# A change to a kernel

A Trainium2 kernel in Tile. Each change is traced through the code before it is run; then its result is given, and at the end why.

## The inputs

From the reference program:

~~~python
D_MODEL = 1024
BATCH = 1
SEQ = 512
DEPTH = 1
GRID_W = 64
CTX_LEN = 256
HEAD_DIM = 64
ATTN_HEADS = 8
ATTN_KV_HEADS = 2
GQA_GROUP = ATTN_HEADS // ATTN_KV_HEADS
RET_HEADS = 8
ATTN_WIDTH = ATTN_HEADS * HEAD_DIM
KV_WIDTH = ATTN_KV_HEADS * HEAD_DIM
RET_WIDTH = RET_HEADS * HEAD_DIM
MIX_WIDTH = ATTN_WIDTH + RET_WIDTH
IN_PROJ_WIDTH = ATTN_WIDTH + 2 * KV_WIDTH + 4 * RET_WIDTH
SPLITS = (ATTN_WIDTH, ATTN_WIDTH + KV_WIDTH, ATTN_WIDTH + 2 * KV_WIDTH,
          ATTN_WIDTH + 2 * KV_WIDTH + RET_WIDTH, ATTN_WIDTH + 2 * KV_WIDTH + 2 * RET_WIDTH,
          ATTN_WIDTH + 2 * KV_WIDTH + 3 * RET_WIDTH)
FFN_HIDDEN = -(-8 * D_MODEL // (3 * 256)) * 256
N_MOD = 6
QBLOCK = 128
RET_CHUNK = 128
ROPE_BASE = 10000.0
ATTN_SCALE = HEAD_DIM ** -0.5
EPS = 1e-6
N_MIXERS = 2
N_HY_LAYERS = (DEPTH + N_MIXERS - 1) // N_MIXERS
N_ML_LAYERS = DEPTH // N_MIXERS
SHORT_W = 3
HY_EMB_BANDS = 16
HY_EMB_DIM = 1 + 2 * HY_EMB_BANDS
HY_FILTER_WIDTH = 64
ML_HEADS = 4
def setup_inputs(seed=0):
    out = dict(first_inputs(seed))
    for name, value in second_inputs(seed + 1).items():
        if name != "x":
            out[name + "_2"] = value
    return out
def setup_inputs(seed=0):
    import zlib
    import numpy as np
    out = dict(_drawn_inputs(seed))
    spreads = {}
    factors = {'g_post_mix': 3.685,
     'g_pre_ffn': 2.929,
     'g_post_ffn': 3.753,
     'q_norm_g': 8.0,
     'k_norm_g': 8.0,
     'mod_b_2': 3.708,
     'norm_g_2': 8.0,
     'final_g_2': 19.845,
     'hy_b_in_2': 8.0,
     'hy_sc_b_2': 8.0,
     'hy_f_b1_2': 8.0,
     'hy_f_b2_2': 8.0,
     'hy_f_b3_2': 7.363,
     'hy_freq_2': 8.0,
     'hy_b_out_2': 200.0,
     'ffn_conv_b_2': 58.98}
    for name, (base, spread) in spreads.items():
        noise = np.random.default_rng([zlib.crc32(name.encode()), seed]).standard_normal(out[name].shape)
        drawn = base * np.exp(spread * noise) if base else spread * noise
        out[name] = jnp.asarray(drawn.astype(out[name].dtype))
    for name, factor in factors.items():
        out[name] = (out[name] * factor).astype(out[name].dtype)
    return out
~~~

## The kernel

This version passes the check below. Parts that the changes do not touch are left out, as marked.

~~~python
import math
from contextlib import ExitStack
import numpy as np
import concourse.bass as bass
from concourse import mybir
from concourse.masks import make_identity
F32 = mybir.dt.float32
F32R = mybir.dt.float32r
AF = mybir.ActivationFunctionType
ALU = mybir.AluOpType
AX = mybir.AxisListType
PSUM = bass.MemoryType.PSUM
DRAM = bass.MemoryType.DRAM
D = 1024
N = 512
NCTX = 256
KD = 8
FH = 2816
EPS = 1e-6
C1 = 6.28125
C2 = 2.0 * math.pi - C1
MAGIC = 12582912.0
PI_LO = 3.1415925
NT4 = 28
NQ = 3
POS = (0, 1)
LOG = (1, 3)
NFR = 5
FOFF = 0
NF1 = 55 - 12
FH_ = 4
NT2 = 12
PARTS1 = ((0, 6), (6, 11))
PARTS2 = ((0, 6), (6, 11))
def build(ctx, tc, d):
    nc = tc.nc
    V, A, G, PE = nc.vector, nc.scalar, nc.gpsimd, nc.tensor
    uid = [0]
    def nm(s):
        uid[0] += 1
        return f"{s}_{uid[0]}"
    const = ctx.enter_context(tc.tile_pool(name="const", bufs=1))
    tmp = ctx.enter_context(tc.tile_pool(name="tmp", bufs=2))
    dram = ctx.enter_context(tc.tile_pool(name="dram", bufs=1, space=DRAM))
    psp = ctx.enter_context(tc.tile_pool(name="psp", bufs=2, space=PSUM))
    def t4(shape, dt=F32):
        return tmp.tile(shape, dt, tag="t4", name=nm("t4"), bufs=NT4)
    def t2(shape, dt=F32):
        return tmp.tile(shape, dt, tag="t2", name=nm("t2"), bufs=NT2)
    def sm(shape, dt=F32):
        return tmp.tile(shape, dt, tag="sm", name=nm("sm"), bufs=12)
    def pa2():
        return psp.tile([128, 2, 512], F32, tag="pa", name=nm("pa"), bufs=2)
    def pb():
        return psp.tile([128, 512], F32, tag="pb", name=nm("pb"), bufs=3)
    def pg():
        return psp.tile([128, 512], F32, tag="pg", name=nm("pg"), bufs=1)
    def f(ap):
        return ap.bitcast(F32)
    def split(hi, lo, src, eng=V):
        A.activation(hi, src, AF.Copy)
        eng.tensor_tensor(lo, src, f(hi), op=ALU.subtract)
    def wload(view, shape, own=True):
        raw = tmp.tile(shape, F32, tag="raw", name=nm("raw"), bufs=4)
        nc.sync.dma_start(out=raw, in_=view)
        if own:
            hi = tmp.tile(shape, F32R, tag="hi", name=nm("hi"), bufs=4)
            lo = tmp.tile(shape, F32R, tag="lo", name=nm("lo"), bufs=4)
        else:
            hi, lo = t4(shape, F32R), t4(shape, F32R)
        split(hi, lo, raw)
        return hi, lo
    def mm3(ps, pairs, start=True, stop=True):
        ops = ([(a, c) for a, b, c, e in pairs] + [(a, e) for a, b, c, e in pairs]
               + [(b, c) for a, b, c, e in pairs])
        for i, (l, r) in enumerate(ops):
            PE.matmul(ps, l, r, start=start and i == 0, stop=stop and i == len(ops) - 1)
    def bcl(a, n):
        return a.rearrange("p (m o) -> p m o", o=1).to_broadcast([a.shape[0], a.shape[1], n])
    def hchunks(n):
        his, los = [], []
        for _ in range(n):
            a = t4([128, 2, 512], F32R)
            his.append(a[:, 0])
            los.append(a[:, 1])
        return his, los
    ident = const.tile([128, 128], F32, name="ident")
    make_identity(nc, ident)
    mhalf = const.tile([128, 8], F32, name="mhalf")
    G.memset(mhalf, -0.5)
    def rstd(out, ms):
        G.tensor_scalar(out, ms, 1.0, EPS, op0=ALU.mult, op1=ALU.add)
        G.tensor_tensor(out, out, mhalf[:, :out.shape[-1]], op=ALU.pow)
    tabs = {}
    def load_tabs(i0, i1):
        raws = {}
        for i in range(i0, i1):
            raws[i] = t2([128, 4, 128])
            nc.sync.dma_start(out=raws[i], in_=d["k_tab"][:, 4 * i:4 * i + 4])
        return raws
    def split_tabs(raws):
        for i, raw in raws.items():
            hl = t4([128, 2, 4, 128], F32R)
            split(hl[:, 0], hl[:, 1], raw)
            tabs[i] = hl
    def tb(i):
        return tabs[i // 4][:, 0, i % 4], tabs[i // 4][:, 1, i % 4]
    def load_tok(src, eng=None):
        t = t4([128, 1024])
        (eng or nc.sync).dma_start(out=t, in_=src)
        return t
    vrows = t2([128, 4, 128])
    nc.sync.dma_start(out=vrows, in_=d["p_rows"].rearrange("(b p) e -> p b e", p=128))
    cols = const.tile([128, 512], F32, name="cols")
# ... lines 115 to 118 left out
    def col(key, i=0, w=1):
        return cols[:, _ROWS[key] + i:_ROWS[key] + i + w]
# ... lines 121 to 123 left out
    sel12 = const.tile([12, 12, 32], F32, name="sel12")
    V.tensor_copy(sel12, ident[:12, :12].rearrange("p (a o) -> p a o", o=1).to_broadcast([12, 12, 32]))
    cm = const.tile([128, 2, 8, 32], F32, name="cm")
    V.memset(cm, 0.0)
    csl = const.tile([128, 24], F32, name="csl")
# ... lines 129 to 132 left out
    modc = const.tile([128, 2, 48], F32, name="modc")
    modcc = const.tile([128, 16], F32, name="modcc")
    msave = dram.tile([2, 12, 512], F32, name="msave")
    def fr(shape):
        return tmp.tile(shape, F32, tag="fr", name=nm("fr"), bufs=NFR)
    def mod_round(blk, r):
        w = d["w_mod"] if blk == 0 else d["mod_w_2"]
        ps = pg()
        for h in range(2):
            for k in range(8):
# ... lines 143 to 147 left out
                else:
                    n = 8 * h + k
                    raw = t4([128, 1024]) if n > 11 else tmp.tile([128, 1024], F32, tag=("raw", "hi", "lo")[n % 3],
# ... lines 151 to 157 left out
                if k == 7:
                    if h == 0:
                        br = fr([12, 512])
                        nc.sync.dma_start(out=br, in_=d["b_mod"] if blk == 0 else d["mod_b_2"])
                    for g in range(4):
                        PE.matmul(ps[32 * g:32 * g + 32, 256 * h:256 * h + 256], sel12[:, 4 * r + 2 * h + g // 2],
# ... lines 164 to 168 left out
        V.tensor_copy(ms, ps)
        pt = pg()
        for q in range(4):
            PE.transpose(pt[:, 128 * q:128 * q + 128], ms[:, 128 * q:128 * q + 128], ident)
        yield
        src = pt.rearrange("p (h q g e) -> p h g q e", h=2, q=2, g=4)
        def put(dst, j):
            for h in range(2):
                V.tensor_copy(dst[:, 8 * h:8 * h + 8].rearrange("p (g q) -> p g q", g=4), src[:, h, :, :, j])
# ... lines 178 to 185 left out
    def make_gate(blk, i, gpost):
        dst = t4([128, 1024])
        src = msave[blk, 2 * i:2 * i + 2].rearrange("a e -> (a e)")
        nc.sync.dma_start(out=dst, in_=src.partition_broadcast(128))
        if gpost is not None:
            G.tensor_tensor(dst, dst, gpost, op=ALU.mult)
        return dst
    scol = const.tile([128, 5, 8], F32, name="scol")
    def make_scale(i, sc, gk, g0=0):
        V.scalar_tensor_tensor(scol[:, i], sc, 1.0, col(gk, g0, 8), op0=ALU.add, op1=ALU.mult)
    wor = []
    def load_wor(ch2):
        t = t4([128, 2, 512])
        for h in range(2):
            src = d["hy_f_wout_2"].rearrange("k (w n) -> k w n", w=2)[:, :, 512 * ch2:512 * ch2 + 512]
            nc.sync.dma_start(out=t[64 * h:64 * h + 64], in_=src)
        wor.append(t)
# ... lines 203 to 205 left out
    negt = const.tile([128, 4], F32, name="negt")
# ... lines 207 to 218 left out
    fbt = fpar[:, 192:196]
    hcur = None
    for l in range(3):
        ps = pb()[:, 0:256]
        for h in range(2):
            p = slice(64 * h, 64 * h + 64)
            if l == 0:
                q = slice(64 * h, 64 * h + 33)
                PE.matmul(ps[p], fpar[q, 0:64], fpar[q, 196 + 256 * h:452 + 256 * h], start=True, stop=True,
                          tile_position=(64 * h, 64 * h))
            else:
                PE.matmul(ps[p], fpar[p, 64 * l:64 * l + 64], hcur[p], start=True, stop=True,
                          tile_position=(64 * h, 64 * h))
# ... lines 232 to 234 left out
        V.tensor_scalar(kq, u, 1.0 / (2.0 * math.pi), MAGIC, op0=ALU.mult, op1=ALU.add)
        V.tensor_scalar(kq, kq, MAGIC, None, op0=ALU.subtract)
        for cst in (C1, C2):
            V.scalar_tensor_tensor(u, kq, -cst, u, op0=ALU.mult, op1=ALU.add)
# ... lines 239 to 242 left out
    hrd = t2([128, 256], F32R)
    A.activation(hrd, hcur, AF.Copy)
    for h in range(2):
        p = slice(64 * h, 64 * h + 64)
        o = slice(256 * h, 256 * h + 256)
        A.activation(hst[0:64, o], hrd[p].bitcast(F32), AF.Copy)
        V.tensor_tensor(hst[64:128, o], hcur[p], f(hrd[p]), op=ALU.subtract)
    kspec = dram.tile([128, 4, 4, 2, 256], F32, name="kspec")
    ones = const.tile([128, 32], F32, name="ones")
    V.memset(ones, 1.0)
    FC = [0, 1, 2, 3]
    FCN = {2: 4, 3: 5}
    FS = [6, 7, 8, 9]
    FSN = {2: 10, 3: 11}
    def fwd_terms(part, name):
        base, neg = (FC, FCN) if part == 0 else (FS, FSN)
        r0 = 0 if name[0] == "P" else 1
        r1 = r0 + 2
        return [(base[r0], r0), (neg[r1] if name[1:] else base[r1], r1)]
    sinv = const.tile([128, 8], F32, name="sinv")
    f_ab, f_in = {}, {}
    def two():
        ps = pa2()
        return ps[:, 0], ps[:, 1]
    def filter_in(q):
        src = wor[q // 2][:, :, 256 * (q % 2):256 * (q % 2) + 256]
        pm = t2([128, 2, 256])
        for i, op in enumerate((ALU.add, ALU.subtract)):
            G.tensor_tensor(pm[:, i], src[:, 0], src[:, 1], op=op)
        wo = t4([128, 2, 2, 256], F32R)
        split(wo[:, 0], wo[:, 1], pm)
        win_ = t4([128, 4, 256])
        for r in range(4):
            A.activation(win_[:, r], delta[:, 256 * q:256 * q + 256], AF.Exp, scale=negt[:, r:r + 1])
        f_in[q] = wo, win_
    def filter_taps(q, bank):
        wo, win_ = f_in.pop(q)
        hvs, ab, avs = [], [], []
        for r in range(4):
            ps = bank()
            for l in range(2):
                PE.matmul(ps, hst[:, 128 * r:128 * r + 128], wo[:, l].rearrange("p w e -> p (w e)"),
                          start=l == 0, stop=l == 1)
            hv = t2([128, 2, 256])
            V.tensor_tensor(hv, ps.rearrange("p (w e) -> p w e", w=2),
                            win_[:, r:r + 1].to_broadcast([128, 2, 256]), op=ALU.mult)
            if r == 0:
                h0 = t2([1, 256])
                V.tensor_tensor(h0, hv[0:1, 0], hv[0:1, 1], op=ALU.add)
                V.tensor_scalar(hv[0:1], h0.rearrange("p (o e) -> p o e", o=1).to_broadcast([1, 2, 256]), 0.5, None,
                                op0=ALU.mult)
            hvs.append(hv)
        for r in range(4):
            hl = t4([128, 2, 2, 256], F32R)
            split(hl[:, 0], hl[:, 1], hvs[r], G if r in LOG else V)
            ab.append(hl)
        for r in range(4):
            av_ = t2([128, 2, 256])
            A.activation(av_, hvs[r], AF.Abs)
            V.tensor_tensor(av_[:, 0], av_[:, 0], av_[:, 1], op=ALU.max)
            avs.append(av_)
        ps = bank()
        for c in range(2):
            for r in range(4):
                PE.matmul(ps[:, 32 * c:32 * c + 32], avs[r][:, 0, 128 * c:128 * c + 128], ones, start=r == 0, stop=r == 3)
        V.reciprocal(sinv[:, 2 * q:2 * q + 2], ps[:, 0:64:32])
        f_ab[q] = ab
    def filter_dft(q, banks):
        ab = f_ab.pop(q)
        kb = [t4([128, 2, 2, 256]) for _ in range(2)]
        def tr(ps, part, tpart, name):
            mm3(ps, [(tb(ti)[0], tb(ti)[1], ab[r][:, 0, part], ab[r][:, 1, part]) for ti, r in fwd_terms(tpart, name)])
        for i, (pn_, qn_) in enumerate((("P", "Q"), ("P'", "Q'"))):
            pp, pq_ = banks() if banks else (None, pg())
            for part in range(2):
                tr(pq_[:, 256 * part:256 * part + 256], part, part if i == 0 else 1 - part, qn_)
            qs_ = t2([128, 512])
            if i == 0:
                A.activation(qs_, pq_, AF.Copy)
            else:
                A.activation(qs_[:, 0:256], pq_[:, 0:256], AF.Copy)
                A.activation(qs_[:, 256:512], pq_[:, 256:512], AF.Copy, scale=-1.0)
            pp = pp if banks else pg()
            for part in range(2):
                tr(pp[:, 256 * part:256 * part + 256], part, part, pn_)
            for n, op in enumerate((ALU.add, ALU.subtract)):
                V.tensor_tensor(kb[n][:, i].rearrange("p a e -> p (a e)"), pp, qs_, op=op)
        for n in range(2):
            nc.sync.dma_start(out=kspec[:, q, 2 * n:2 * n + 2], in_=kb[n])
    for _ in first:
        pass
    make_scale(0, modc[:, 0, 8:16], "g_pre_mix")
    make_scale(1, modcc[:, 8:16], "g_pre_mix")
    def fillers():
        yield from mod_round(0, 1)
        yield from mod_round(0, 2)
        make_scale(2, modc[:, 0, 32:40], "g_pre_ffn")
        yield from mod_round(1, 0)
        make_scale(3, modc[:, 1, 8:16], "norm_g", 0)
        yield
        for r in range(1, 3):
            yield from mod_round(1, r)
        make_scale(4, modc[:, 1, 32:40], "norm_g", 8)
        yield
    filler = fillers()
    def fill(n=1):
        with tc.high_priority(offset=-FOFF):
            for _ in range(n):
                next(filler, None)
    class NormT:
        def __init__(self, scale, bias, hi, lo):
            self.scale, self.bias, self.hi, self.lo, self.xh = scale, bias, hi, lo, {}
        def tile(self, t, src, keep=True):
            ss = sm([128, 2])
            xn = t4([128, 1024]) if keep else src
            junk = tmp.tile([128, 1024], F32, tag="junk", name=nm("junk"), bufs=1)
            A.activation(junk, src, AF.Square, scale=1.0 / 32, accum_out=ss[:, 0:1])
            rstd(ss[:, 1:2], ss[:, 0:1])
            V.tensor_scalar(xn, src, ss[:, 1:2], None, op0=ALU.mult)
            self.xh[t] = xn
        def pair(self, t, alt=False):
            scale, bias = self.scale, self.bias
            o = slice(128 * (t - 1), 128 * (t - 1) + 256)
            for c0 in range(0, 8, 2):
                ps = pg() if alt and c0 % 4 == 2 else pb()
                for c in range(c0, c0 + 2):
                    for u in range(2):
                        p0 = 256 * (c - c0) + 128 * u
                        PE.transpose(ps[:, p0:p0 + 128], self.xh[t - 1 + u][:, 128 * c:128 * c + 128], ident)
                hf = t2([128, 512])
                for c in range(c0, c0 + 2):
                    pc = ps[:, 256 * (c - c0):256 * (c - c0) + 256]
                    hc = hf[:, 256 * (c - c0):256 * (c - c0) + 256]
                    A.activation(self.hi[c][:, o], pc, AF.Identity, bias=bias[:, c:c + 1], scale=scale[:, c:c + 1])
                    V.tensor_scalar(hc, pc, scale[:, c:c + 1], bias[:, c:c + 1], op0=ALU.mult, op1=ALU.add)
                    eng = G if c0 % 4 == 2 else V
                    eng.tensor_tensor(self.lo[c][:, o], hc, f(self.hi[c][:, o]), op=ALU.subtract)
    c_hi, c_lo = [], []
    for _ in range(4):
        t = t4([128, 2, 2, 256], F32R)
        c_hi += [t[:, 0, i] for i in range(2)]
        c_lo += [t[:, 1, i] for i in range(2)]
    split_tabs(raws)
    filter_in(0)
    for q in range(NQ + 1):
        if q < NQ - 1:
            filter_in(q + 1)
        if q < NQ:
            filter_taps(q, pb)
        if q > 0:
            filter_dft(q - 1, two)
    ntc = NormT(scol[:, 1], modcc[:, 0:8], c_hi, c_lo)
    for t in range(2):
        ntc.tile(t, tok_in["ctx", t], keep=False)
    h_hi, h_lo = hchunks(8)
    nt = NormT(scol[:, 0], modc[:, 0, 0:8], h_hi, h_lo)
    for t in range(4):
        nt.tile(t, tok_in["x", t], keep=False)
    ntc.pair(1)
    nt.pair(1)
    nt.pair(3)
    rope = t2([128, 2, 4, 64])
    nc.sync.dma_start(out=rope, in_=d["k_rope"])
    pbc = const.tile([128, 144], F32, name="pbc")
    nc.sync.dma_start(out=pbc, in_=d["p_bcast"].partition_broadcast(128))
    qkg = pbc[:, 0:128].rearrange("p (a e) -> p a e", a=2)
    ropeg = t4([128, 2, 2, 4, 64])
    for s in range(2):
        for e in range(2):
            G.tensor_tensor(ropeg[:, s, e], rope[:, e],
                            qkg[:, s].rearrange("p (o e) -> p o e", o=1).to_broadcast([128, 4, 64]), op=ALU.mult)
            if s == 0:
                G.tensor_scalar(ropeg[:, s, e], ropeg[:, s, e], 0.125, 0.0, op0=ALU.mult, op1=ALU.add)
    rpos = const.tile([128, 4], F32, name="rpos")
    nc.sync.dma_start(out=rpos, in_=d["k_rpos"])
    lg = const.tile([128, 2, 8], F32, name="lg")
    A.activation(lg, pbc[:, 128:144].rearrange("p (a e) -> p a e", a=2), AF.Exp)
    V.tensor_scalar(lg, lg, -1.0, None, op0=ALU.mult)
    qdec = const.tile([128, 8, 2], F32, name="qdec")
    kdec = const.tile([128, 8, 2], F32, name="kdec")
    for i in range(2):
        A.activation(qdec[:, :, i], lg[:, i], AF.Exp, scale=rpos[:, i:i + 1])
        A.activation(kdec[:, :, i], lg[:, i], AF.Exp, scale=rpos[:, 2 + i:3 + i])
    V.tensor_scalar(kdec, kdec, 0.125, None, op0=ALU.mult)
    cdec = const.tile([128, 8], F32, name="cdec")
    for i in range(2):
        s = slice(64 * i, 64 * i + 64)
        A.activation(cdec[s], lg[s, i], AF.Exp, scale=128.0)
    dm = t2([128, 4, 128])
    nc.sync.dma_start(out=dm, in_=d["k_dist"])
    mask = t4([128, 8, 128])
    for h in range(8):
        mt = t2([128, 2, 128])
        for i in range(2):
            A.activation(mt[:, i], dm[:, i], AF.Exp, scale=lg[:, i, h:h + 1])
        G.tensor_tensor(mt, mt, dm[:, 2:4], op=ALU.mult)
        G.tensor_tensor(mask[:, h], mt[:, 0], mt[:, 1], op=ALU.add)
    win = d["w_in"].rearrange("(k p) n -> p k n", p=128)
    def proj(c0, w, toks):
        out = {}
        big = [pa2(), pa2()]
        for t in toks:
            out[t] = pb() if t in ("c0", "c1") else big[t // 2][:, t % 2]
        ks = 1024 // w
        for k0 in range(0, 8, ks):
            wh, wl = wload(win[:, k0:k0 + ks, c0:c0 + w], [128, ks, w])
            for t in toks:
                xh, xl, u = (c_hi, c_lo, int(t[1])) if t in ("c0", "c1") else (h_hi, h_lo, t)
                s = slice(128 * u, 128 * u + 128)
                mm3(out[t][:, :w], [(xh[k0 + k][:, s], xl[k0 + k][:, s], wh[:, k], wl[:, k]) for k in range(ks)],
                    start=k0 == 0, stop=k0 + ks == 8)
        return out
    def stage(ps, w):
        st_ = [t4([128, 2, w]) for _ in range(2)]
        for t in ORD:
            A.activation(st_[t // 2][:, t % 2], ps[t][:, :w], AF.Copy)
        for t in range(4):
            ps[t] = st_[t // 2][:, t % 2]
    ORD = (0, 3, 1, 2)
    def rope_apply(out, src, cosb, sinb, nh):
        s3 = src.rearrange("p (h e) -> p h e", h=nh)
        bc = lambda a: a.rearrange("p (o e) -> p o e", o=1).to_broadcast([128, nh, 64])
        a = t2([128, nh, 64])
        b = t2([128, nh, 64])
        V.tensor_tensor(a, s3, bc(cosb), op=ALU.mult)
        V.tensor_tensor(b, s3, bc(sinb), op=ALU.mult)
        G.tensor_tensor(out[:, :, 0:32], a[:, :, 0:32], b[:, :, 32:64], op=ALU.subtract)
        G.tensor_tensor(out[:, :, 32:64], b[:, :, 0:32], a[:, :, 32:64], op=ALU.add)
    def T4(dst, src_of, eng=None):
        pt = pb()
        for c in range(4):
            PE.transpose(pt[:, 128 * c:128 * c + 128], src_of(c), ident)
        A.activation(dst, pt.rearrange("p (c e) -> p c e", c=4), AF.Copy)
    ALLT = ["c0", "c1", 0, 1, 2, 3]
    vr = [t4([128, 2, 512]) for _ in range(2)]
    vrc = t4([128, 2, 512])
    vch = lambda k: vrc[:, int(k[1])] if k in ("c0", "c1") else vr[k // 2][:, k % 2]
    pv = proj(1792, 512, ALLT)
    for t in ALLT:
        A.activation(vch(t), pv[t], AF.Copy)
    def filter_small(q):
        filter_in(q)
        filter_taps(q, pg)
        filter_dft(q, None)
    def later(p):
        for q in range(NQ, 4):
            if POS[q - 4] == p:
                filter_small(q)
    later(0)
    kT = [t4([128, 4, 256]) for _ in range(2)]
    st = [t4([128, 2, 512]) for _ in range(2)]
    stn = lambda n: st[n // 2][:, n % 2]
    pk = proj(1280, 512, ["c0", "c1", 0, 3, 1, 2])
    stage(pk, 512)
    later(1)
    kfb = {}
    cur = [None]
    def state_step(s, cf, cb):
        ps = pb()
        for h in range(8):
            for i, c in ((0, cf), (1, cb)):
                PE.matmul(ps[64 * i:64 * i + 64, 64 * h:64 * h + 64], kfb[c][:, h, i], vch(c)[:, 64 * h:64 * h + 64],
                          start=True, stop=True, tile_position=(0, 64 * i))
        if s == 0:
            cur[0] = t2([128, 512])
            V.tensor_copy(cur[0], ps)
            return
        dec = t2([128, 512])
        V.tensor_tensor(dec.rearrange("p (h e) -> p h e", h=8), cur[0].rearrange("p (h e) -> p h e", h=8),
                        bcl(cdec, 64), op=ALU.mult)
        if s < 4:
            cur[0] = t2([128, 512])
            V.tensor_tensor(cur[0], dec, ps, op=ALU.add)
            A.activation(stn(s - 1)[0:64], cur[0][0:64], AF.Copy)
            A.activation(stn(4 - s)[64:128], cur[0][64:128], AF.Copy)
        else:
            V.tensor_tensor(stn(3)[0:64], dec[0:64], ps[0:64], op=ALU.add)
            V.tensor_tensor(stn(0)[64:128], dec[64:128], ps[64:128], op=ALU.add)
    for ta, tb_, steps in (("c0", "c1", (0, 1)), (0, 3, (2,)), (1, 2, (3, 4))):
        for t in (ta, tb_):
            ps = pk[t]
            kfb[t] = t4([128, 8, 2, 64])
            if t in ("c0", "c1"):
                for i in range(2):
                    V.tensor_tensor(kfb[t][:, :, i], ps.rearrange("p (h e) -> p h e", h=8), bcl(kdec[:, :, i], 64), op=ALU.mult)
            else:
                kn = t2([128, 8, 64])
                rope_apply(kn, ps, rope[:, 0, t], rope[:, 1, t], 8)
                for i in range(2):
                    (V, G)[i].tensor_tensor(kfb[t][:, :, i], kn, bcl(kdec[:, :, i], 64), op=ALU.mult)
                T4(kT[t // 2][:, :, 128 * (t % 2):128 * (t % 2) + 128],
                   lambda c: kn[:, 2 * c:2 * c + 2].rearrange("p h e -> p (h e)"))
        for i, s in enumerate(steps):
            state_step(s, ta if i == 0 else tb_, tb_ if i == 0 else ta)
    later(2)
    pq = proj(768, 512, [0, 1, 2, 3])
    stage(pq, 512)
    later(3)
    qn, qT, qfT = {}, {}, {}
    for t in range(4):
        qn_ = t2([128, 8, 64])
        rope_apply(qn_, pq[t], rope[:, 0, t], rope[:, 1, t], 8)
        qT[t] = t2([128, 4, 128])
        T4(qT[t], lambda c: qn_[:, 2 * c:2 * c + 2].rearrange("p h e -> p (h e)"))
        qfb = t4([128, 8, 2, 64])
        for i in range(2):
            (V, G)[i].tensor_tensor(qfb[:, :, i], qn_, bcl(qdec[:, :, i], 64), op=ALU.mult)
        qfT[t] = t4([128, 8, 128])
        for hh in range(2):
            T4(qfT[t][:, 4 * hh:4 * hh + 4], lambda c: qfb[:, 4 * hh + c].rearrange("p i e -> p (i e)"))
    later(4)
    rhl = [t4([128, 2, 4, 128], F32R) for _ in range(4)]
    r_hi = [lambda t, c=c: rhl[t][:, 0, c] for c in range(4)]
    r_lo = [lambda t, c=c: rhl[t][:, 1, c] for c in range(4)]
    ams, ocs = {}, {}
    def r_score(t):
        am = t4([128, 8, 128])
        pts = [pb(), pb()]
        for c in range(4):
            for hh in range(2):
                p0 = 64 * hh
                PE.matmul(pts[hh][:, 128 * c:128 * c + 128], kT[t // 2][p0:p0 + 64, c, 128 * (t % 2):128 * (t % 2) + 128],
                          qT[t][p0:p0 + 64, c], start=True, stop=True, tile_position=(p0, 0))
        for hh in range(2):
            V.tensor_tensor(am[:, hh:8:2], pts[hh].rearrange("p (c e) -> p c e", c=4), mask[:, hh:8:2], op=ALU.mult)
        ams[t] = am
    def r_out(t):
        po = pb()
        for h in range(8):
            s = slice(64 * h, 64 * h + 64)
            PE.matmul(po[:, s], ams[t][:, h], vr[t // 2][:, t % 2, s], start=True, stop=False)
            PE.matmul(po[:, s], qfT[t][:, h], stn(t)[:, s], start=False, stop=True)
        o3 = po.rearrange("p (h e) -> p h e", h=8)
        mu = sm([128, 3, 8])
        V.tensor_reduce(mu[:, 0], o3, axis=AX.X, op=ALU.add)
        V.tensor_scalar(mu[:, 0], mu[:, 0], 1.0 / 64, None, op0=ALU.mult)
        oc = t2([128, 8, 64])
        V.tensor_tensor(oc, o3, bcl(mu[:, 0], 64), op=ALU.subtract)
        sq = t2([128, 8, 64])
        A.activation(sq, oc, AF.Square, scale=0.125)
        V.tensor_reduce(mu[:, 1], sq, axis=AX.X, op=ALU.add)
        rstd(mu[:, 2], mu[:, 1])
        ocs[t] = oc, mu
    def r_gate(t):
        oc, mu = ocs.pop(t)
        sg = sgate[t // 2][:, t % 2]
        G.tensor_tensor(oc, oc, bcl(mu[:, 2], 64), op=ALU.mult)
        V.tensor_tensor(sg, sg, oc.rearrange("p h e -> p (h e)"), op=ALU.mult)
    def r_trans(t):
        sg = sgate[t // 2][:, t % 2]
        pt = pb()
        for c in range(4):
            PE.transpose(pt[:, 128 * c:128 * c + 128], sg[:, 128 * c:128 * c + 128], ident)
        hl = rhl[t]
        p3 = pt.rearrange("p (c e) -> p c e", c=4)
        A.activation(hl[:, 0], p3, AF.Copy)
        V.tensor_tensor(hl[:, 1], p3, f(hl[:, 0]), op=ALU.subtract)
    akT = [[t4([128, 2, 384], F32R) for _ in range(2)] for _ in range(2)]
    av = [t4([128, 3, 2, 128], F32R) for _ in range(2)]
    pkv = proj(512, 256, ALLT)
    kvs = t4([128, 4, 256])
    for t in range(4):
        A.activation(kvs[:, t], pkv[t][:, :256], AF.Copy)
    kvc = t2([128, 2, 256])
    for i in range(2):
        A.activation(kvc[:, i], pkv[ALLT[i]][:, :256], AF.Copy)
    def akv(src, t0, n):
        k4 = src[:, :, 0:128].rearrange("p t (h e) -> p t h e", h=2)
        ss = sm([128, 2, 8])
        sq = t2([128, 4, 128])[:, 0:n]
        A.activation(sq, src[:, :, 0:128], AF.Square, scale=0.125)
        V.tensor_reduce(ss[:, 0, 0:2 * n], sq.rearrange("p t (h e) -> p (t h) e", h=2), axis=AX.X, op=ALU.add)
        rstd(ss[:, 1, 0:2 * n], ss[:, 0, 0:2 * n])
        kn = t2([128, 4, 2, 64])[:, 0:n]
        rs = ss[:, 1, 0:2 * n]
        if t0 == 0:
            V.tensor_tensor(kn, k4, qkg[:, 1].rearrange("p (t h e) -> p t h e", t=1, h=1).to_broadcast([128, n, 2, 64]),
                            op=ALU.mult)
        else:
            bc = lambda e: ropeg[:, 1, e].rearrange("p t (h e) -> p t h e", h=1).to_broadcast([128, 4, 2, 64])
            a = t2([128, 4, 2, 64])
# ... lines 624 to 630 left out
        for t in range(n):
            kk = t2([128, 2, 2, 2, 64], F32R)
            kt = kf[:, 2 * t:2 * t + 2]
            A.activation(kk[:, :, 0], kt.rearrange("p h (o e) -> p h o e", o=1).to_broadcast([128, 2, 2, 64]), AF.Copy)
            V.tensor_tensor(kk[:, :, 1], kt.rearrange("p h (o e) -> p h o e", o=1).to_broadcast([128, 2, 2, 64]),
                            f(kk[:, :, 0]), op=ALU.subtract)
# ... lines 637 to 642 left out
            for g in range(2):
                A.activation(akT[g][u // 3][:, :, 128 * (u % 3):128 * (u % 3) + 128],
                             pt[:, 256 * g:256 * g + 256].rearrange("p (l e) -> p l e", l=2), AF.Copy)
            vps = src[:, t, 128:256].rearrange("p (h e) -> p h e", h=2)
            va = av[u // 3][:, u % 3]
            A.activation(va[:, :, 0:64], vps, AF.Copy)
            V.tensor_tensor(va[:, :, 64:128], vps, f(va[:, :, 0:64]), op=ALU.subtract)
    akv(kvc, 0, 2)
# ... lines 651 to 663 left out
    def aq(t):
        ps = paq[t]
        ss = sm([128, 2, 8])
        sq = t2([128, 512])
        A.activation(sq, ps, AF.Square, scale=0.125)
        V.tensor_reduce(ss[:, 0], sq.rearrange("p (h e) -> p h e", h=8), axis=AX.X, op=ALU.add)
        rstd(ss[:, 1], ss[:, 0])
        qn_ = t2([128, 8, 64])
        rope_apply(qn_, ps, ropeg[:, 0, 0, t], ropeg[:, 0, 1, t], 8)
        aqn[t] = qn_, ss
    def aq_t(t):
        qn_, ss = aqn.pop(t)
        qf = t2([128, 8, 64])
        V.tensor_tensor(qf, qn_, bcl(ss[:, 1], 64), op=ALU.mult)
        qs = t4([128, 8, 128], F32R)
        A.activation(qs[:, :, 0:64], qf, AF.Copy)
        V.tensor_tensor(qs[:, :, 64:128], qf, f(qs[:, :, 0:64]), op=ALU.subtract)
        for hh in range(2):
# ... lines 682 to 684 left out
            for c2 in range(2):
                A.activation(aqT[2 * hh + c2][:, :, 128 * t:128 * t + 128],
                             pt[:, 256 * c2:256 * c2 + 256].rearrange("p (c e) -> p c e", c=2), AF.Copy)
    aq(0)
    aq(1)
# ... lines 690 to 708 left out
    def rowvec(key):
        t = t4([128, 1024])
        nc.sync.dma_start(out=t, in_=d[key].partition_broadcast(128))
        return t
# ... lines 713 to 730 left out
    def a_trans(h, qh, u):
# ... lines 732 to 735 left out
        for kh in range(2):
# ... lines 737 to 739 left out
            p3 = pt[:, :384].rearrange("p (c e) -> p c e", c=3)
            o = slice(128 * u, 128 * u + 128)
            A.activation(pT[kh][0][:, :, o], p3, AF.Copy)
            V.tensor_tensor(pT[kh][1][:, :, o], p3, f(pT[kh][0][:, :, o]), op=ALU.subtract)
    def a_out(h, qh):
# ... lines 745 to 753 left out
        lo = t2([64, 256])
        A.activation(lo, po[64:128], AF.Copy)
        V.tensor_tensor(att[h // 2][64 * (h % 2):64 * (h % 2) + 64, 256 * qh:256 * qh + 256], po[0:64], lo, op=ALU.add)
        if h % 2 == 1 and qh == 1:
            split(m_hi[h // 2], m_lo[h // 2], att.pop(h // 2))
    LAG = 2
# ... lines 760 to 767 left out
    def at(a, t):
        return a(t) if callable(a) else a[:, 128 * t:128 * t + 128]
    def out_mm(ps, w, hi, lo, k0, t, nk):
        mm3(ps, [(at(hi[k0 + k], t), at(lo[k0 + k], t), w[0][:, k], w[1][:, k]) for k in range(2)],
            start=k0 == 0, stop=k0 + 2 == nk)
    def out_load(view, k, hf):
        return wload(view[:, k:k + 2, 512 * hf:512 * hf + 512], [128, 2, 512])
    def out_part(view, hi, lo, nk, n0, finish):
        for hf in range(2):
            big = pa2()
            po = [big[:, 0], big[:, 1]]
            if hf == 0:
                big = pa2()
                po += [big[:, 0], big[:, 1]]
            else:
                po += [pb(), pb()]
            for k0 in range(0, nk, 2):
# ... lines 785 to 789 left out
    def out_last(view, hi, lo, nk, n0, finish):
        po = [[pb(), pb()], [pb(), pg()]]
        for p in range(2):
            if p == 1:
# ... lines 794 to 809 left out
    xsave = dram.tile([512, 1024], F32, name="xsave")
    def finish(t, po):
        ss = sm([128, 4])
        for h in range(2):
            junk = t2([128, 512])
            A.activation(junk, po[h], AF.Square, scale=1.0 / 32, accum_out=ss[:, h:h + 1])
        V.tensor_scalar(ss[:, 2:3], ss[:, 0:1], ss[:, 1:2], EPS, op0=ALU.add, op1=ALU.add)
        G.tensor_tensor(ss[:, 3:4], ss[:, 2:3], mhalf[:, 0:1], op=ALU.pow)
        for h in range(2):
            o = slice(512 * h, 512 * h + 512)
            g_ = t2([128, 512])
            V.scalar_tensor_tensor(g_, po[h], ss[:, 3:4], gate[:, o], op0=ALU.mult, op1=ALU.mult)
            V.tensor_tensor(xt[t][:, o], xt[t][:, o], g_, op=ALU.add)
        nc.sync.dma_start(out=xsave[128 * t:128 * t + 128], in_=xt[t])
        nt0.tile(t, xt[t])
# ... lines 825 to 827 left out
    def up_pair(view, c0, hi, lo, ps):
        for k0 in range(0, 8, 4):
            wh, wl = wload(view[:, k0:k0 + 4, c0:c0 + 256], [128, 4, 256])
            for i in range(2):
                s = slice(128 * i, 128 * i + 128)
                mm3(ps[i], [(wh[:, k, s], wl[:, k, s], hi[k0 + k], lo[k0 + k]) for k in range(4)],
                    start=k0 == 0, stop=k0 == 4)
        return ps
    def up_first(view, cs, hi, lo, pss, mid):
        ws = [[wload(view[:, k0:k0 + 4, c0:c0 + 256], [128, 4, 256]) for k0 in (0, 4)] for c0 in cs]
        for th in range(2):
            o = slice(256 * th, 256 * th + 256)
            for w, ps in zip(ws, pss):
                for i in range(2):
                    s = slice(128 * i, 128 * i + 128)
                    mm3(ps[i][:, o], [(w[k // 4][0][:, k % 4, s], w[k // 4][1][:, k % 4, s], hi[k][:, o], lo[k][:, o])
                                      for k in range(8)])
            if th == 0:
                mid()
    def pairs_ps():
        big = pa2()
        return [big[:, 0], big[:, 1]], [pb(), pb()]
    def ffn(hi, lo, w_up, w_dn, act, part_done, start, finish, parts, mid):
        upv = w_up.rearrange("(k p) n -> p k n", p=128)
        dnv = w_dn.rearrange("(k p) n -> p k n", p=128)
        for part, (p0, p1) in enumerate(parts):
            nch = 2 * (p1 - p0)
            hh, hl = [], []
            for jp in range(p0, p1):
# ... lines 857 to 861 left out
                if jp == 0:
                    up_first(upv, cs, hi, lo, pss, mid)
                else:
                    for c0, ps in zip(cs, pss):
                        up_pair(upv, c0, hi, lo, ps)
                for i in range(2):
                    j = 2 * jp + i
                    act(j, pss[1][i], pss[0][i], hh[j - 2 * p0], hl[j - 2 * p0])
            if part == len(parts) - 1:
                start()
                out_last(dnv, hh, hl, nch, 2 * p0, finish)
            else:
                out_part(dnv, hh, hl, nch, 2 * p0, part_done)
    def act1(j, ap, bp, oh, ol):
        s = t2([128, 512])
        A.activation(s, ap, AF.Silu)
        V.tensor_tensor(s, s, bp, op=ALU.mult)
        split(oh, ol, s)
# ... lines 880 to 882 left out
    def part1(t, hf, ps):
        if hf == 0:
            y[t] = t4([128, 1024])
        A.activation(y[t][:, 512 * hf:512 * hf + 512], ps, AF.Copy)
    def start1():
        un["gate"] = make_gate(0, 5, rowvec("g_post_ffn"))
        un["x"] = [load_tok(xsave[128 * t:128 * t + 128]) for t in range(4)]
    def finish1(t, po):
        ss = sm([128, 2])
        for h in range(2):
            o = slice(512 * h, 512 * h + 512)
            V.tensor_tensor(y[t][:, o], po[h], y[t][:, o], op=ALU.add)
        junk = tmp.tile([128, 1024], F32, tag="junk", name=nm("junk"), bufs=1)
        A.activation(junk, y[t], AF.Square, scale=1.0 / 32, accum_out=ss[:, 0:1])
        rstd(ss[:, 1:2], ss[:, 0:1])
        V.scalar_tensor_tensor(y[t], y[t], ss[:, 1:2], un["gate"], op0=ALU.mult, op1=ALU.mult)
        V.tensor_tensor(y[t], un["x"][t], y[t], op=ALU.add)
        nc.sync.dma_start(out=xsave[128 * t:128 * t + 128], in_=y[t])
        nt1.tile(t, y[t])
# ... lines 902 to 909 left out
    cbias = const.tile([128, 24], F32, name="cbias")
    V.tensor_tensor(cbias, col("sc_w", 24, 24), col("hy_b_in", 0, 24), op=ALU.mult)
    V.tensor_tensor(cbias, cbias, col("sc_b", 0, 24), op=ALU.add)
    def hy_conv(ps, cidx, out):
        pr = t2([128, 512])
        A.activation(pr, ps, AF.Identity, bias=col("hy_b_in", cidx))
        A.activation(out, ps, AF.Identity, bias=cbias[:, cidx:cidx + 1], scale=col("sc_w", 24 + cidx))
        V.scalar_tensor_tensor(out[:, 1:512], pr[:, 0:511], col("sc_w", cidx), out[:, 1:512], op0=ALU.mult, op1=ALU.add)
        V.scalar_tensor_tensor(out[:, 0:511], pr[:, 1:512], col("sc_w", 48 + cidx), out[:, 0:511], op0=ALU.mult, op1=ALU.add)
    z = {}
    def hy_z(cp):
        cs = (1024 + 256 * cp, 2048 + 256 * cp)
        pss = pairs_ps()
        if cp == 0:
            up_first(hin, cs, u_hi, u_lo, pss, lambda: nt1.pair(3, True))
        else:
            for c0, ps in zip(cs, pss):
                up_pair(hin, c0, u_hi, u_lo, ps)
# ... lines 928 to 936 left out
    def hy_x0(cp):
        big = pa2()
        p0 = up_pair(hin, 256 * cp, u_hi, u_lo, [big[:, 0], big[:, 1]])
        h, l = hchunks(2)
        for i in range(2):
            c = 2 * cp + i
            a_ = t2([128, 512])
            hy_conv(p0[i], c, a_)
            V.tensor_tensor(a_, a_, z[cp][:, i], op=ALU.mult)
            split(h[i], l[i], a_)
        o_hi.extend(h)
        o_lo.extend(l)
    IC0, IC1, IC2, IC2N, IC3, IS0N, IS1N, IS2, IS2N, IS3, IS3N, IC1N = range(12, 24)
    def hy_long(cb):
# ... lines 951 to 963 left out
        def trz(ps, name):
            for pt_ in range(2):
                mm3(ps[:, 256 * pt_:256 * pt_ + 256],
                    [(tb(ti)[0], tb(ti)[1], zT[0][:, r], zT[1][:, r]) for ti, r in fwd_terms(pt_, name)])
        Z = [t4([128, 2, 512]) for _ in range(2)]
        Zk = lambda k: Z[k // 2][:, k % 2]
        pp = pa2()
        trz(pp[:, 0], "P")
        trz(pp[:, 1], "Q")
        qs_ = t2([128, 512])
        A.activation(qs_, pp[:, 1], AF.Copy)
        V.tensor_tensor(Zk(0), pp[:, 0], qs_, op=ALU.add)
        V.tensor_tensor(Zk(2), pp[:, 0], qs_, op=ALU.subtract)
        pp = pa2()
        trz(pp[:, 0], "P'")
        trz(pp[:, 1], "Q'")
        qs_ = t2([128, 2, 256])
        A.activation(qs_[:, 0], pp[:, 1, 256:512], AF.Copy)
        A.activation(qs_[:, 1], pp[:, 1, 0:256], AF.Copy, scale=-1.0)
        qf_ = qs_.rearrange("p a e -> p (a e)")
        V.tensor_tensor(Zk(1), pp[:, 0], qf_, op=ALU.add)
        V.tensor_tensor(Zk(3), pp[:, 0], qf_, op=ALU.subtract)
        Y = [t4([128, 2, 2, 256]) for _ in range(2)]
        Yk = lambda k: Y[k // 2][:, k % 2]
# ... lines 988 to 996 left out
        E = []
# ... lines 998 to 1011 left out
        for r in (0, 2, 1, 3):
            ps = pb()[:, 0:256]
            mm3(ps, [(tb(ti)[0], tb(ti)[1], src[:, 0, a_], src[:, 1, a_]) for ti, src, a_ in terms[r]])
            A.activation(yn[r // 2][:, r % 2], ps, AF.Copy)
        for c2 in range(2):
            c = 2 * cb + c2
# ... lines 1018 to 1029 left out
    fill(99)
    gate1 = make_gate(1, 2, None)
    bo = rowvec("hy_b_out_2")
    G.tensor_tensor(bo, bo, gate1, op=ALU.mult)
# ... lines 1034 to 1039 left out
    def finish_h(t, po):
        for h in range(2):
            o = slice(512 * h, 512 * h + 512)
            g_ = t2([128, 512])
            V.tensor_tensor(g_, po[h], gate1[:, o], op=ALU.mult)
            V.tensor_tensor(xt[t][:, o], xt[t][:, o], g_, op=ALU.add)
        nt2.tile(t, xt[t])
        if t == 1:
            nt2.pair(1)
    out_last(d["hy_w_out_2"].rearrange("(k p) n -> p k n", p=128), o_hi, o_lo, 8, 0, finish_h)
    def cw(tap, j):
        i = 22 * tap + j
        return col("conv_w", i) if i < 99 else col("conv_w2", i - 99)
    def act2(j, ap, gp, oh, ol):
        acc = t2([128, 512])
        A.activation(acc, gp, AF.Identity, bias=col("conv_b", j), scale=cw(4, j))
        a3 = acc.rearrange("p (r c) -> p r c", r=8)
        g3 = gp.rearrange("p (r c) -> p r c", r=8)
# ... lines 1058 to 1067 left out
        V.tensor_tensor(acc, acc, ap, op=ALU.mult)
        split(oh, ol, acc)
    gate2 = make_gate(1, 5, None)
    fg = rowvec("final_g_2")
    def part2(t, hf, ps):
        o = slice(512 * hf, 512 * hf + 512)
        g_ = t2([128, 512])
        V.tensor_tensor(g_, ps, gate2[:, o], op=ALU.mult)
        G.tensor_tensor(xt[t][:, o], xt[t][:, o], g_, op=ALU.add)
    def finish2(t, po):
        for h in range(2):
            o = slice(512 * h, 512 * h + 512)
            g_ = t2([128, 512])
            V.tensor_tensor(g_, po[h], gate2[:, o], op=ALU.mult)
            V.tensor_tensor(xt[t][:, o], xt[t][:, o], g_, op=ALU.add)
        ss = sm([128, 2])
        junk = t4([128, 1024])
        A.activation(junk, xt[t], AF.Square, scale=1.0 / 32, accum_out=ss[:, 0:1])
        rstd(ss[:, 1:2], ss[:, 0:1])
        V.scalar_tensor_tensor(junk, xt[t], ss[:, 1:2], fg, op0=ALU.mult, op1=ALU.mult)
        nc.sync.dma_start(out=d["out"][128 * t:128 * t + 128], in_=junk)
    ffn(f_hi, f_lo, d["ffn_w_up_2"], d["ffn_w_down_2"], act2, part2, lambda: None, finish2, PARTS2, lambda: nt2.pair(3, True))
def _constants():
    f4 = np.float32
    tok = np.arange(N)
    inv = np.power(f4(10000.0), -np.arange(16, dtype=f4) / f4(16)).astype(f4)
    ang = np.concatenate([(tok // 64).astype(f4)[:, None] * inv, (tok % 64).astype(f4)[:, None] * inv], -1).astype(f4)
    cos, sin = np.cos(ang).astype(f4), np.sin(ang).astype(f4)
    perm = (4 * np.arange(128)[None, :] + np.arange(4)[:, None]).reshape(-1)
    t = np.linspace(0.0, 1.0, N).astype(f4)
    w = (f4(2.0 * math.pi) * np.arange(N, dtype=f4) / f4(N)).astype(f4)
    bands = np.linspace(1e-4, 15.0, 16).astype(f4)
    bw = (bands[None, :] * w[:, None]).astype(f4)
    pos = np.concatenate([t[:, None], np.cos(bw), -np.sin(bw)], -1).astype(f4)
    delta = np.abs(np.linspace(math.log(1e-2) / 1.5, math.log(1e-2) / 0.3, D)).astype(f4)
    j = np.arange(128)
    diff = (j[None, :] - j[:, None]).astype(f4)
    dist = np.stack([np.maximum(diff, 0), np.maximum(-diff, 0), 0.125 * (diff >= 0), 0.125 * (diff <= 0)], 1).astype(f4)
    rpos = np.stack([j + 1, 128 - j, 127 - j, j], 1).astype(f4)
    fr = np.arange(128)
    C, S = [], []
    for r in range(4):
        n = 4 * np.arange(128) + r
        th = np.pi * ((2 * fr[None, :] + 1) * n[:, None] % 2048) / 1024.0
        C.append(np.cos(th))
        S.append(np.sin(th))
# ... lines 1114 to 1124 left out
_ROWS = {
# ... lines 1126 to 1128 left out
_SHAPES = {
# ... lines 1130 to 1161 left out
def kernel(**inputs):
# ... lines 1163 to 1167 left out
    for name, a in arrays.items():
        d[name[3:]] = nc.dram_tensor(name, a.shape, mybir.dt.from_np(a.dtype), kind="ExternalInput").ap()
    d["out"] = nc.dram_tensor("out_0", (N, D), F32, kind="ExternalOutput").ap()
# ... lines 1171 to 1175 left out
~~~

## The check

Each version is built for the chip and then run in the instruction-level simulator with its race detector on. The run must end, and the outputs must be finite and agree with the reference within bounds. A version can fail by a data race, a semaphore race, a deadlock, NaN or inf, wrong values, a read of memory that it has not written, or a refusal by the build. The simulator fills memory that was never written with NaN and refuses most reads of bytes that still belong to an earlier tile. Tile gives a tile its slot at its first write; tiles of one tag take their slots in the order in which the code first writes them, while other ready work may be reordered; a deadlock over slots is found when the kernel is built.

## Change 1, to the kernel above

~~~diff
--- before.py
+++ after.py
@@ -23,7 +23,7 @@
 PI_LO = 3.1415925
 NT4 = 28
 NQ = 3
-POS = (0, 1)
+POS = (0, 2)
 LOG = (1, 3)
 NFR = 5
 FOFF = 0
~~~

### Trace

1. The diff has one hunk: `POS = (0, 1)` becomes `POS = (0, 2)`. `POS` is read only in `later(p)`. It decides where `filter_small` runs, and so touches tags `t4` (28 slots), `t2` (12), PSUM tag `pg` (1) and the DRAM tile `kspec`. No shape changes.

2. Which call moves? With `NQ = 3`, `for q in range(NQ, 4)` gives only q=3, and `POS[q - 4]` is `POS[-1]`. That was 1 and is now 2. So `filter_small(3)` leaves `later(1)`, after `stage(pk, 512)`, for `later(2)`, after the state loop and before `pq = proj(768, ...)`. It still runs exactly once, so `kspec[:, 3]` is still written, as is `sinv[:, 6:8]`.

3. Are the PSUM banks at risk? `filter_taps(q, pg)` and `filter_dft(q, None)` use the single `pg` bank in turn: `pq_` is copied to `qs_` before `pp = pg()` is written. At the new place all `pk` banks have been consumed. This closes on the copy into `qs_`.

4. Does `t2` run short? At the new place only `rope`, and for a short while the last `cur`/`dec`, are held from the printed code. The filter peaks near `hvs` 4 plus `avs` 4; `hvs` falls away with its `Abs` reads, then `qs_` takes one. From the printed lines nothing here exceeds 12.

5. Count `t4` at the old place, at the `kb` writes of q=3. `tabs` 0..2 hold tables 0 to 11: 3. `c_hi`/`c_lo`: 4, needed until `pkv = proj(512, 256, ALLT)`. `h_hi`/`h_lo`: 8. `ropeg` 1, `mask` 1, `vr` 2, `vrc` 1, and the staged `pk` tiles 2. That is 22. `kT` and `st` are created but not yet written, so they hold no slot. With `hl` 4 and `kb` 2 the total is 28, exactly `NT4`.

6. Does the state loop itself still fit, with the filter's own inputs held longer? `wor[1]` is read by `filter_in(3)`, so it stays live through the loop; where `delta` lives is not printed. Counting both, 25 are held after step 1, and `kfb[0]`, `kT[0]`, `kfb[3]`, `kT[1]` would make 29. The write of `kT[1]` can wait, however: `state_step(2, 0, 3)` reads `kfb`, `vr` and `t2` tiles, needs no new `t4` slot, and frees both `kfb` tiles. That place closes by reordering.

7. Count `t4` at the new place. The loop has finished with the staged `pk` tiles (2), `vrc` (1) and every `kfb`. But it has written `kT` (2, read by `r_score`) and `st` (2, read by `r_out`). So: `tabs` 3, c 4, h 8, `ropeg` 1, `mask` 1, `vr` 2, `kT` 2, `st` 2 = 23. `wo` and `win_` have ended once the four `hv` are formed, and `wor[1]` ends with `pm`. Then `hl` 4 makes 27, `kb[0]` 28, and `kb[1]` would be the 29th.

8. Can something free a slot before `kb[1]` is written? Its first write is at i=0, n=1 of `filter_dft`. The four `hl` are read again at i=1 by `P'` and `Q'`. So are all three table tiles: tables 0, 1, 4, 5, 6, 7, 10, 11. The i=1 products need `pg`, whose one bank holds `pp` until that same n=1 subtraction reads it. So `hl`, `tabs` and `kb[0]` cannot end.

9. Can later work run ahead and free c or h? `pq` products can run, since `wload` uses its own tags. But `stage(pq, 512)` needs `t4` slots, which come after `kb[1]` in the tag's order. Its two `pa2` tiles therefore stay held; `pkv` writes its c0 and c1 products to `pb` tiles, which come after those of the `T4` calls for `qT` and `qfT` in that tag's order, and these calls need the staged `pq`, so c is not released. h, `ropeg`, `mask`, `vr`, `kT` and `st` wait for readers further on, behind `qfT` and the like, also `t4`. No release is possible.

10. Do left-out lines matter? `aq_t`, `a_score` and others come later in the program; unseen earlier `t4` holders could only raise the count. The 23 rests on printed lines.

11. Finding: 29 `t4` tiles must live together in 28 slots, and `kb[1]` waits on releases that wait on `kb[1]`. No stale read or wrong value is met earlier. The forecast is a slot deadlock, found as the kernel is built.

Verdict before the run: it deadlocks (chance of passing: 4 in 100).

### Result

The version deadlocked.

~~~text
DeadlockException: Deadlock detected!
Tile fr_505_2759 (needed by I-2761, InstDMACopy from kernel.py::147) is waiting for a slot of tag 'fr' of pool 'tmp' (bufs=5); all of that tag's slots are held by fr_500_2742, fr_501_2743, fr_502_2750, fr_503_2751, fr_504_2758.
Tile pa_361_1892 (needed by I-1926, InstMatmult from kernel.py::77) is waiting for a slot of tag 'pa' of pool 'psp' (bufs=2); all of that tag's slots are held by pa_299_1634, pa_300_1635.
Tile hi_436_2385 (needed by I-2387, InstActivation from kernel.py::61) is waiting for a slot of tag 'hi' of pool 'tmp' (bufs=4); all of that tag's slots are held by hi_366_1898, hi_369_1976, hi_430_2325, hi_433_2355.
Tile raw_487_2639 (needed by I-2640, InstDMACopy from kernel.py::65) is waiting for a slot of tag 'raw' of pool 'tmp' (bufs=4); all of that tag's slots are held by raw_435_2383, raw_438_2413, raw_481_2579, raw_484_2609.
Tile pg_296_1601 (needed by I-1602, InstMatmult from kernel.py::77) is waiting for a slot of tag 'pg' of pool 'psp' (bufs=1); all of that tag's slots are held by pg_295_1586.
Tile t4_292_1570 (needed by I-1600, InstTensorTensor from kernel.py::329) is waiting for a slot of tag 't4' of pool 'tmp' (bufs=28); all of that tag's slots are held by t4_142_714, t4_143_715, t4_144_716, t4_145_717, t4_146_718, t4_147_719, t4_148_720, t4_149_721, t4_183_894, t4_185_918, t4_194_959, t4_195_960, t4_213_1140, t4_214_1141, t4_215_1142, t4_216_1143, t4_282_1535, t4_283_1538, t4_284_1541, t4_285_1544, t4_291_1569, t4_50_296, t4_51_297, t4_52_298, t4_53_299, t4_54_300, t4_55_303, t4_56_306.
If the tiles on a line above must be live at the same time, raise bufs= for their tag or give some of them another tag.
  line 1171, in kernel: with _tile.TileContext(nc, schedule_with_timeline_sim=True) as tc, ExitStack() as ctx:
~~~

## Trying a fix

Steps 7 to 9 found it: the `t4` line lists 28 holders, `t4_291` being `kb[0]`, and `t4_292` is `kb[1]`, refused at line 329; `pg_296` waits behind it. The pair needs slots outside `t4`; tag `raw` has four of equal size, emptied by `split`.

~~~diff
--- before.py
+++ after.py
@@ -310,5 +310,6 @@
     def filter_dft(q, banks):
         ab = f_ab.pop(q)
-        kb = [t4([128, 2, 2, 256]) for _ in range(2)]
+        kb = [t4([128, 2, 2, 256]) if banks else tmp.tile([128, 2, 2, 256], F32, tag="raw", name=nm("raw"), bufs=4)
+              for _ in range(2)]
         def tr(ps, part, tpart, name):
             mm3(ps, [(tb(ti)[0], tb(ti)[1], ab[r][:, 0, part], ab[r][:, 1, part]) for ti, r in fwd_terms(tpart, name)])
~~~

With `kb` of q=3 in `raw`, `t4` peaks at 27 by the trace's count, and no SBUF is added. Earlier `raw` tiles end at their splits; those of `pq` queue behind `kb`, whose products need no later `raw`, and each `kb` ends at its store to `kspec`. The later `t4` demand equals that of the passing version. The remaining risk is a left-out holder or a changed schedule, which seems small. Chance of passing: 90 in 100.

The patched version passed the check.

The run confirms that q=3 can stay at `later(2)` with both `kb` tiles in `raw`; it was not run on a chip. The fault is cured. The forecast's 27 is a count for the filter block alone. Given up is some freedom of the loads: `raw` tiles of `pq` queue behind `kb`. By the count only one tile is over 28, so the sentence that the pair needs slots outside `t4` says more than the count shows; moving `kb[1]` alone was not run.

## Why change 1 failed

The rule is that a tile without a free slot waits for a release, and later tiles of its tag wait behind it; a release that itself needs that tile never comes. It comes from the stated order of first writes within a tag and from the build's report. Before the change, `kT` and `st` were first written after both `kb` tiles of q=3, so its 28 tiles fitted.

On a chip. The build stops while the instructions are being ordered, so no program exists and nothing reaches a chip.

The trace in hindsight. The forecast was right. Step 7 decided it by its count, and steps 8 and 9 closed the cycle. The report's holders fit the count: seven for c and tables, eight for h, four for `ropeg`, `mask` and `vr`, four for `kT` and `st`, four `hl`, and `kb[0]`.

Step 6 allowed a slot for `delta`, whose home is not printed. The wait at `kb[1]` shows that the state loop did not block first. Step 10's doubt about left-out holders is settled: the list leaves no slot over for any. The patched version, which takes only `kb` of q=3 out of `t4`, bears the count out.

To carry over. When a change moves a block to a later place, recount the live tiles of each tag it allocates from at each of its allocations, including tiles first written between the old place and the new. Where the count exceeds the slots, check whether the readers of some live tile can run without that allocation.
